# A change to a kernel

A Trainium2 kernel in raw Bass. Each change is traced through the code before it is run; then its result is given, and at the end why.

## The inputs

From the reference program:

~~~python
D_MODEL = 2048
BATCH = 1
SEQ = 128
DEPTH = 1
DEC_BATCH = 1
DEC_SEQ = 256
PAST_LEN = 128
GRID_W = 64
N_HEADS = 16
N_KV_HEADS = 4
HEAD_DIM = D_MODEL // N_HEADS
Q_WIDTH = N_HEADS * HEAD_DIM
KV_WIDTH = N_KV_HEADS * HEAD_DIM
HY_WIDTH = D_MODEL // 2
HY_SHORT_K = 3
HY_EMB_DIM = 33
HY_FILTER_HIDDEN = 64
HY_FAST_DECAY = 0.3
HY_SLOW_DECAY = 1.5
HY_DECAY_TARGET = 1e-2
N_BRANCH = 2
IN_WIDTH = Q_WIDTH + 2 * KV_WIDTH + 3 * HY_WIDTH + N_BRANCH * D_MODEL
N_EXPERTS = 16
EXPERT_FF = D_MODEL // 2
CAPACITY_FACTOR = 2
Q_BLOCK = 128
ROPE_THETA = 10000.0
NORM_EPS = 1e-6
kernel_name = 'hybrid_diffusion_attn_hyena_ec_step'
~~~

The reference program's inputs, by name, type and shape:

~~~text
x_prompt: float32 [1, 128, 2048]
x_sample: float32 [1, 256, 2048]
cache_k_ctx: float32 [1, 1, 128, 4, 128]
cache_v_ctx: float32 [1, 1, 128, 4, 128]
c: float32 [1, 2048]
c_ctx: float32 [2048]
w_ada: float32 [1, 2048, 12288]
b_ada: float32 [1, 12288]
g_pre_mix: float32 [1, 2048]
g_post_mix: float32 [1, 2048]
g_pre_ffn: float32 [1, 2048]
g_post_ffn: float32 [1, 2048]
w_in: float32 [1, 2048, 10240]
q_norm_g: float32 [1, 128]
k_norm_g: float32 [1, 128]
w_attn_o: float32 [1, 2048, 2048]
hy_conv_w: float32 [1, 3, 3072]
hy_conv_b: float32 [1, 3072]
hy_f1_w: float32 [1, 33, 64]
hy_f1_b: float32 [1, 64]
hy_sin_freq: float32 [1, 64]
hy_f2_w: float32 [1, 64, 64]
hy_f2_b: float32 [1, 64]
hy_f3_w: float32 [1, 64, 2048]
hy_skip: float32 [1, 1024]
w_hy_o: float32 [1, 1024, 2048]
w_out: float32 [1, 2048, 2048]
w_router: float32 [1, 2048, 16]
w_exp_gate: float32 [1, 16, 2048, 1024]
w_exp_up: float32 [1, 16, 2048, 1024]
w_exp_down: float32 [1, 16, 1024, 2048]
~~~

## The kernel

This version passes the check below. Parts that the changes do not touch are left out, as marked.

~~~python
from contextlib import ExitStack
import math
import numpy as np
import concourse.bass as bass
from concourse import mybir
F32 = mybir.dt.float32
ALU = mybir.AluOpType
ACT = mybir.ActivationFunctionType
AX_X = mybir.AxisListType.X
ds = bass.ds
P = 128
D = 2048
KT = D // P
NC_ = 512
HK = 8
TC, TL = 128, 256
T = TC + TL
MT = T // P
SEG = ((0, TC), (TC, T))
NH, NKV, HD = 16, 4, 128
GRP = NH // NKV
KVW = NKV * HD
HYW = D // 2
# ... lines 24 to 26 left out
FF = D // 2
CAPC, CAPL = 2 * TC // NE, 2 * TL // NE
# ... lines 29 to 31 left out
HF = 64
HE = 33
# ... lines 34 to 39 left out
ADA_A = 8
# ... lines 41 to 43 left out
SHIFT1, SCALE1, GATE1, SHIFT2, SCALE2, GATE2 = range(6)
C_COND, C_BADA, C_GPRE1, C_GPOST1, C_GPRE2, C_GPOST2, C_CW, C_CB, C_SKIP = 0, 32, 128, 144, 160, 176, 192, 264, 288
N_COLS = 296
T_ID, T_SEL2, T_SEL16, T_SLOT = 0, 128, 130, 146
N_TABS = 178
def paired(k):
    return slice(2 * P * (k // 2) + k % 2, 2 * P * (k // 2 + 1), 2)
def build(nc, x_prompt, x_sample, cache_k, cache_v, cols, w_ada, w_in, qk_g, w_attn_o, f1_w, f_vec, f2_w,
# ... lines 52 to 54 left out
    with ctx:
        def sb(name, n):
            return ctx.enter_context(nc.sbuf_tensor(name, [P, n], F32))
        def sem(name):
            return ctx.enter_context(nc.semaphore(name))
        def view(t, off, *dims):
            n = int(np.prod(dims))
            v = t[:, off:off + n]
            if len(dims) == 1:
                return v
            names = "abcd"[:len(dims)]
            return v.rearrange(f"p ({' '.join(names)}) -> p {' '.join(names)}",
                               **{k: d for k, d in zip(names[1:], dims[1:])})
        ring_t = sb("ring", 4 * HK * NC_)
        RA, RB, RC = sb("RA", MT * D), sb("RB", MT * D), sb("RC", MT * D)
        RE, RF, RG = sb("RE", 2 * MT * D), sb("RF", 3072), sb("RG", 2048)
        KC = sb("KC", N_COLS + N_TABS)
        MODS = sb("MODS", 192 + 64 + 64)
        SM = sb("SM", 136)
        ring = view(ring_t, 0, 4, HK, NC_)
# ... lines 75 to 77 left out
        ident = KC[:, N_COLS + T_ID:N_COLS + T_ID + P]
# ... lines 79 to 81 left out
        mod = view(MODS, 0, 96, 2)
        amp = view(MODS, 192, 2, KT, 2)
        gout = view(MODS, 256, 2, KT, 2)
        spec = view(RA, 0, 3, 2, HYW)
# ... lines 86 to 89 left out
        hT = view(RB, 0, KT, T)
        scat = view(RB, 0, NE // 2, T)
        ye = view(RB, 3072, 4, NC_)
        xn = view(RC, 0, MT, D)
        Z = view(RC, 0, 3, 2, NC_)
        dft_t = view(RC, 3072, 2560)
        fwd_l, fwd_c = view(RC, 3072, 2, 2, TL), view(RC, 4096, 2, TC)
        inv_l, inv_c = view(RC, 4352, 2, 2, TL), view(RC, 5376, 2, TC)
        rope_t = view(RC, 5632, 2, 2, HD)
        mixT = view(RC, 0, KT, T)
        selG = view(RC, 0, MT, NE // 2, P)
# ... lines 101 to 112 stand in the diff
        qN = [view(t, off, 4, MT, HD) for t, off in q_at]
        kcN, vcN = view(RE, 10752, KVW), view(RE, 11264, KVW)
        mix = view(RE, 0, MT, D)
        wr_amp = view(RE, 6144, 2, KT, 32)
# ... lines 117 to 123 left out
        sq_scr = view(RF, 0, D)
# ... lines 125 to 130 left out
        hTe = view(RF, 1152, HK, SLOTS)
        hTe_last = view(RF, 2048, HK, SLOTS)
        rowbuf = view(RG, 0, NC_)
        condS = view(RG, 512, KT, 32)
# ... lines 135 to 140 stand in the diff
        wr = view(RG, 0, KT, 32)
        ones = view(RG, 512, P)
        diag = view(RF, 2048, 2, NC_)
        lgr = view(RG, 512, T)
# ... lines 145 to 149 left out
        ss = view(SM, 0, 12)
        neghalf = view(SM, 124, 12)
        rstd = view(SM, 24, 12)
# ... lines 153 to 157 left out
        aff = view(SM, 60, MT, NE)
        vsel = view(SM, 0, MT, NE)
        smx = view(SM, 108, MT)
        m8 = view(SM, 112, 8)
# ... lines 162 to 168 stand in the diff
            return PS[p0:p1, b, off:off + n]
        landed = [sem(f"landed{j}") for j in range(4)]
        blocks_used = sem("blocks_used")
        hy_tile, qkv_tile, gate_tile, proj_tile, wo_tile = (
            sem(n) for n in ("hy_tile", "qkv_tile", "gate_tile", "proj_tile", "wo_tile"))
# ... lines 174 to 185 stand in the diff
        u_ready, u_tr, u_cp, u_dft, z_ready, z_inv, yh_done = (
            sem(n) for n in ("u_ready", "u_tr", "u_cp", "u_dft", "z_ready", "z_inv", "yh_done"))
        qkv_raw, q_ms, q_rstd, qk_done, v_done, rope_done = (
            sem(n) for n in ("qkv_raw", "q_ms", "q_rstd", "qk_done", "v_done", "rope_done"))
        at_trk, at_kT, at_trq, at_qT, at_s, at_max, at_exp, at_norm, at_trp, at_pa, at_pb, at_o, at_oc = (
            sem(n) for n in ("at_trk", "at_kT", "at_trq", "at_qT", "at_s", "at_max", "at_exp", "at_norm",
                             "at_trp", "at_pa", "at_pb", "at_o", "at_oc"))
        mod2_read, mod3_read = sem("mod2_read"), sem("mod3_read")
        one_ready, ada_used, acc_ready = sem("one_ready"), sem("ada_used"), sem("acc_ready")
        wo_mul, ms2, rstd2, diag_ready, g_bc, g_used = (
            sem(n) for n in ("wo_mul", "ms2", "rstd2", "diag_ready", "g_bc", "g_used"))
        wr_zero, wr_split, b_mm, b_copied = (sem(n) for n in ("wr_zero", "wr_split", "b_mm", "b_copied"))
        res_ready, sumsq3, sumsq_r, ms3, rstd3s, tr2, tr2_v, tr2_a = (
            sem(n) for n in ("res_ready", "sumsq3", "sumsq_r", "ms3", "rstd3s", "tr2", "tr2_v", "tr2_a"))
        lg_mm, lg_cp, lg_nat, lg_sub, lg_exp, aff_ready, aff_tr, v_ready, v_tr, sel_ready, sel2_ready = (
            sem(n) for n in ("lg_mm", "lg_cp", "lg_nat", "lg_sub", "lg_exp", "aff_ready", "aff_tr",
                             "v_ready", "v_tr", "sel_ready", "sel2_ready"))
        gat, gat_lv, gat_ca, gat2, gat2_a = (sem(n) for n in ("gat", "gat_lv", "gat_ca", "gat2", "gat2_a"))
        selg_zero, ye_zero, sg_ready, sg_tr, sg_cp = (
            sem(n) for n in ("selg_zero", "ye_zero", "sg_ready", "sg_tr", "sg_cp"))
        facc_zero, xe_st, sc_st, e_silu, e_h, e_htr, e_hT, e_yc, e_sc, e_acc = (
            sem(n) for n in ("facc_zero", "xe_st", "sc_st", "e_silu", "e_h", "e_htr", "e_hT", "e_yc", "e_sc",
# ... lines 208 to 211 left out
        B_HY = ADA_A // 2
# ... lines 213 to 228 left out
        def block(w, h, c):
            return w[h * HK * P:(h + 1) * HK * P, ds(c * NC_, NC_)].rearrange("(k p) n -> p k n", p=P)
# ... lines 231 to 234 left out
        def _(sp):
            def turn(b, parts):
                for j, (w, h, c) in enumerate(parts):
                    if b is not None:
                        sp.wait_ge(blocks_used, b * 4 + (j - 3))
                    sp.dma_start(ring[:, j], block(w, h, c)).then_inc(landed[j], 16)
# ... lines 241 to 254 stand in the diff
                    sp.wait_ge(ada_used, i * 2 + (h - 1))
# ... lines 256 to 261 stand in the diff
                else:
                    sp.wait_ge(blocks_used, by_pe(n - 4))
            def half_block(n, w, h, c):
                slot_free(n)
                sp.dma_start(ring[:, n % 4], block(w, h, c)).then_inc(landed[n % 4], 16)
            def two_tiles(n, w, c, s):
                slot_free(n)
                sp.dma_start(wide[:, n % 4], columns_of(w, c, s)).then_inc(landed[n % 4], 16)
# ... lines 270 to 291 left out
            def down_quarter(e, c, r):
                rows = e * FF + r * NC_
                return w_down[rows:rows + NC_, c * NC_:(c + 1) * NC_].rearrange("(k p) n -> p k n", p=P)
            def expert(e, first=False):
                for q in range(PIECES):
# ... lines 297 to 306 left out
                    slot = pieces[:, q % 8, :]
# ... lines 308 to 312 left out
            def last_two():
                e = NE - 2
                base = e * RELEASES
                for q in range(2 * PIECES):
# ... lines 317 to 332 left out
                    slot = pieces[:, q % 8, :]
# ... lines 334 to 343 left out
            for m in range(MT):
                sp.wait_ge(y_ready, m + 1)
                dst = y_prompt if m == 0 else y_sample[(m - 1) * P:m * P, :]
                sp.dma_start(dst, res[:, m, :]).then_inc(out_done, 16)
            sp.wait_ge(out_done, 16 * (MT + 2))
        @blk.tensor
        def _(pe):
            mm, trp = nc.tensor.matmul, nc.tensor.transpose
            def ada(b, j0, rows_bank):
                for h in range(2):
                    pe.wait_ge(landed[j0 + h], b * 16 + 16)
                    for k in range(HK):
                        kk, g = h * HK + k, k % 4
                        last = mm(bank(rows_bank, p0=32 * g, p1=32 * g + 32), condS[:, kk, :],
                                  ring[:, j0 + h, k, :], start=kk < 4, stop=kk >= KT - 4)
                    last.then_inc(blocks_used, 1)
            def ada_cols(c, which, n):
                pe.wait_ge(rows_copied, n + 1)
                src = rowbuf if which == 0 else tmp
                for j in range(4):
# ... lines 364 to 379 stand in the diff
                        for k in range(HK):
                            last = mm(bank(c, T), ring[:, h, k, c * P:(c + 1) * P],
                                      hT[:, h * HK + k, :], start=(h == 0 and k == 0),
                                      stop=(h == 1 and k == HK - 1))
# ... lines 384 to 389 stand in the diff
                    for m in range(MT):
                        if h == 0:
                            pe.wait_ge(free, free_at(m))
                        for k in range(HK):
                            last = mm(bank(b0 + m), lhs[:, h * HK + k, m * P:(m + 1) * P],
                                      ring[:, (n + h) % 4, k, :], start=(h == 0 and k == 0),
                                      stop=(h == 1 and k == HK - 1))
                        if m == MT - 1:
                            last.then_inc(blocks_used, 1)
# ... lines 399 to 437 stand in the diff
                    for half in range(2):
                        n = 4 * j + 2 * cs + half
                        if n >= 4:
                            pe.wait_ge(f_spec_a if n % 2 == 0 else f_spec_v, (n - 4) // 2 + 1)
                        hs = slice(half * NC_, (half + 1) * NC_)
                        if j == 0:
                            last = mm(bank(n % 4), fwd_c[:, cs, :], taps[:, 0, hs], start=True, stop=True)
                        else:
                            for t in range(2):
# ... lines 447 to 462 stand in the diff
                for c in range(4):
                    last = trp(bank(b, P, c * P), hyT[:, 2 * HYT + half * 4 + c, m * P:(m + 1) * P], ident)
                last.then_inc(u_tr, 1)
            def u_spectrum(half, j):
                hs = slice(half * NC_, (half + 1) * NC_)
# ... lines 468 to 497 left out
            def beside_qkv(p):
# ... lines 499 to 520 left out
                    u_spectrum(0, 2)
                elif p == 8:
                    pe.wait_ge(u_cp, 5)
                    u_tokens(1, 2, 5)
# ... lines 525 to 530 stand in the diff
                elif p < 16:
                    pe.wait_ge(z_ready, p - 10)
                    u_spectrum(1, p - 13)
                elif p == 16:
# ... lines 535 to 538 left out
                elif p == 24:
                    pe.wait_ge(qk_done, 1)
                    pe.wait_ge(cache_in, 32)
# ... lines 542 to 701 left out
            def gather(k):
# ... lines 703 to 705 left out
                b, kk, n = 4 + k % 2, paired(k), NE1 * CAPL
# ... lines 707 to 709 left out
            def gather_rest(k):
# ... lines 711 to 718 left out
                b, kk, n = 6 + k % 2, paired(k), NE2 * CAPL
# ... lines 720 to 741 left out
            def expert(e, pair=None, first=False, rest=None, gates=False):
# ... lines 743 to 755 left out
                for i in range(KT // 2):
                    landing(2 * i)
                    landing(2 * i + 1)
                    for k in range(2):
                        kk = 2 * i + k
# ... lines 761 to 820 left out
            def last_two():
# ... lines 822 to 824 left out
                def gate_up(d, beside):
                    pe.wait_ge(xe_st, e + d)
                    for i in range(KT // 2):
# ... lines 828 to 830 left out
                        for k in range(2):
                            kk = 2 * i + k
# ... lines 833 to 899 left out
            last_two()
        @blk.scalar
        def _(act):
# ... lines 903 to 941 stand in the diff
                        act.wait_ge(hy_tile, i * 3 + (j + 1))
                    else:
                        act.wait_ge(blocks_used, i * 2 + (4 * B_HY + 2))
                    A(hyT[:, ds(i * 4 + j, 1), :], bank(j, T), ACT.Identity,
                      bias=col[:, ds(i * 4 + (C_CB + j), 1)],
                      scale=col[:, ds(i * 4 + (C_CW + 24 + j), 1)]).then_inc(conv_mid, 1)
            def u_copy(n, b):
                half, m = n // MT, n % MT
                act.wait_ge(u_tr, n + 1)
                A(uN[:, m, half * NC_:(half + 1) * NC_], bank(b), ACT.Copy).then_inc(u_cp, 1)
            def evict(i, m):
                if m < MT - 1:
                    act.wait_ge(qkv_tile, 2 * i + m + 1)
                else:
                    act.wait_ge(blocks_used, by_pe(qkv_at(i) + 1))
                if i < 2:
                    A((kN, vN)[i][:, m, :], bank(m), ACT.Copy).then_inc(qkv_raw, 1)
                else:
                    A(qN[i - 2][:, :, m, :], bank(m).rearrange("p (h d) -> p h d", h=4), ACT.Copy).then_inc(qkv_raw, 1)
# ... lines 961 to 1000 left out
            def exponentials(h):
                act.wait_ge(at_max, h + 1)
                for t, (lo, hi) in enumerate(((0, 384), (384, 768), (768, 896))):
                    src = (bank(B_S[0], 384), bank(B_S[1], 384), bank(B_S[0], TC, 384))[t]
                    A(prob[:, lo:hi], src, ACT.Exp, bias=nb[:, h % 2, t:t + 1], scale=SCALE,
                      accum_out=rs[:, h % 2, t:t + 1])
# ... lines 1007 to 1044 left out
            for q in range(4):
                for m in range(MT):
# ... lines 1047 to 1050 left out
                    A(sq_scr[:, 0:NC_], bank(3 * (q % 2) + m), ACT.Square,
                      accum_out=ss[:, 4 * m + q:4 * m + q + 1]).then_inc(sumsq3, 1)
# ... lines 1053 to 1111 left out
            def last_two():
# ... lines 1113 to 1125 left out
                def squares(c):
                    for m in range(MT):
                        act.wait_ge(e_acc, 3 + 12 * (NE // 2 - 1) + MT * c + m + 1)
                        A(act_s, facc[:, m, c * NC_:(c + 1) * NC_], ACT.Square,
                          accum_out=ss[:, 4 * m + c:4 * m + c + 1]).then_inc(sumsq4, 1)
                        act.drain()
# ... lines 1132 to 1139 left out
        def _(pool):
            g_ = nc.gpsimd
            g_.memset(condS[:, :, :], 0.0).then_inc(cond_ready, 1)
            g_.memset(halves, 0.0)
            pool.drain()
            for c in range(2):
                g_.memset(halves[64 * c:64 * c + 64, c:c + 1], 1.0).then_inc(one_ready, 1)
                pool.drain()
            g_.memset(neghalf, -0.5)
            pool.drain()
            def inv_root(src_sem, n, cols_, done):
# ... lines 1151 to 1156 stand in the diff
                g_.tensor_tensor(rstd, ss, neghalf, ALU.pow).then_inc(q_rstd, 1)
            pool.wait_ge(mod3_read, 1)
            g_.memset(wr[:, :, :], 0.0)
            g_.memset(ones, 1.0).then_inc(wr_zero, 1)
            pool.wait_ge(wr_zero, 1)
            for j in range(2):
                pool.dma_start(wr.rearrange("p (c j) e -> p c j e", j=2)[:, :, j, 0:NE],
                               w_router.rearrange("(c p j) e -> p c j e", p=P, j=2)[:, :, j, :]).then_inc(wr_in, 16)
            for m in range(MT):
                pool.wait_ge(ms2, m + 1)
                g_.tensor_tensor(rstd[:, m:m + 1], smx[:, m:m + 1], neghalf[:, m:m + 1], ALU.pow).then_inc(rstd2, 1)
            pool.wait_ge(ms3, 1)
            g_.tensor_tensor(rstd_r, ss_r, neghalf[:, 0:MT], ALU.pow).then_inc(rstd3s, 1)
            g_.memset(selG[:, :, :, :], 0.0).then_inc(selg_zero, 1)
            pool.wait_ge(lg_mm, MT)
            g_.memset(ye[:, :, :], 0.0).then_inc(ye_zero, 1)
            pool.wait_ge(gat_lv, KT)
            pool.wait_ge(gat_ca, KT)
            def scatter_matrix(p):
                pool.wait_ge(e_sc, p * 12)
                g_.tensor_copy(s_cur, scat[:, ds(p, 1), :].rearrange("p o t -> p (o t)")).then_inc(sc_st, 1)
# ... lines 1178 to 1195 left out
            g_.memset(ones2, 1.0).then_inc(wr_zero, 1)
# ... lines 1197 to 1206 left out
        def _(dve):
            V = nc.vector
            ts_, tt, stt = V.tensor_scalar, V.tensor_tensor, V.scalar_tensor_tensor
            def mean_square(sem_in, n_in, cols_, width, done):
                dve.wait_ge(sem_in, n_in)
# ... lines 1212 to 1219 stand in the diff
                ts_(r, r, MAGIC, None, ALU.subtract)
                for part in (PI_A, PI_B, PI_C):
                    dve.drain()
                    stt(out=a, in0=r, scalar=-part, in1=a, op0=ALU.mult, op1=ALU.add)
# ... lines 1224 to 1238 stand in the diff
                   col[:, C_BADA + lo:C_BADA + hi].unsqueeze(2).to_broadcast([P, hi - lo, 2]), ALU.add)
                dve.drain()
            def gains(dst, part, gain, add, times=None):
                stt(out=dst, in0=mod[:, part * KT:(part + 1) * KT, :], scalar=add if times is None else times,
                    in1=col[:, gain:gain + KT].unsqueeze(2).to_broadcast([P, KT, 2]),
                    op0=ALU.add if times is None else ALU.mult, op1=ALU.mult)
            def modulate_a(i):
                dve.wait_ge(cols_done, 2 * i + 2)
                for part in (SHIFT1, SCALE1):
                    lo = part * KT + 4 * i
                    last = tt(mod[:, lo:lo + 4, :], PS[:, 6, 2 * lo:2 * lo + 8].rearrange("p (a c) -> p a c", c=2),
                              col[:, C_BADA + lo:C_BADA + lo + 4].unsqueeze(2).to_broadcast([P, 4, 2]), ALU.add)
                last.then_inc(mod1_read, 1)
                dve.drain()
                stt(out=amp[:, 0, 4 * i:4 * i + 4, :], in0=mod[:, SCALE1 * KT + 4 * i:SCALE1 * KT + 4 * i + 4, :],
                    scalar=1.0, in1=col[:, C_GPRE1 + 4 * i:C_GPRE1 + 4 * i + 4].unsqueeze(2).to_broadcast([P, 4, 2]),
                    op0=ALU.add, op1=ALU.mult)
# ... lines 1256 to 1286 stand in the diff
            def outer_taps(i):
                for j in range(4):
                    dve.wait_ge(conv_mid, i * 4 + (j + 1))
                    for tap in range(2):
                        w = col[:, ds(i * 4 + (C_CW + 48 * tap + j), 1)]
                        for lo, hi in SEG:
                            a, b = (lo + 1, hi) if tap == 0 else (lo, hi - 1)
                            o = -1 if tap == 0 else 1
                            last = stt(out=hyT[:, ds(i * 4 + j, 1), a:b].rearrange("p o t -> p (o t)"),
                                       in0=bank(j, b - a, a + o), scalar=w,
                                       in1=hyT[:, ds(i * 4 + j, 1), a:b].rearrange("p o t -> p (o t)"),
                                       op0=ALU.mult, op1=ALU.add)
                        if tap == 0:
                            dve.drain()
                    last.then_inc(conv_free, 1)
            def gated_input(half):
# ... lines 1303 to 1332 stand in the diff
            ada_load(13, N_QKV - 2)
            outer_taps(5)
            gated_input(1)
            def product(half, j):
                hs = slice(half * NC_, (half + 1) * NC_)
                dve.wait_ge(u_dft, 3 * half + j + 1)
# ... lines 1339 to 1351 left out
                tt(Z[:, j, 1, :], Z[:, j, 1, :], tmp, ALU.add).then_inc(z_ready, 1)
# ... lines 1353 to 1695 left out
def tables():
# ... lines 1697 to 1703 left out
    def dft(L):
# ... lines 1705 to 1714 left out
    def positions(L):
# ... lines 1716 to 1721 left out
        lo, hi = math.log(1e-2) / 1.5, math.log(1e-2) / 0.3
# ... lines 1723 to 1727 left out
    decay = np.concatenate([dc, dl]).reshape(MT, P, HYW)
    half = HD // 2
# ... lines 1730 to 1738 left out
def kernel(**inputs):
# ... lines 1740 to 1744 left out
    def pairs(v):
        return np.asarray(v).reshape(-1, P, 2).transpose(0, 2, 1).reshape(-1, P).T
    b_ada = a["b_ada"].reshape(-1)
    cols = np.ascontiguousarray(np.concatenate([
# ... lines 1749 to 1762 stand in the diff
        ("tabs", tabs), ("dft", dft), ("zfeat", zfeat), ("decay", decay), ("rope", rope),
    ]
    outs = [("y_prompt", (TC, D)), ("y_sample", (TL, D)), ("state_k", (TC, KVW)), ("state_v", (TC, KVW))]
    nc = bacc.Bacc("TRN2", target_bir_lowering=False, num_devices=1)
# ... lines 1767 to 1776 left out
~~~

## The check

Each version is built for the chip and then run in the instruction-level simulator with its race detector on. The run must end, and the outputs must be finite and agree with the reference within bounds. A version can fail by a data race, a semaphore race, a deadlock, NaN or inf, wrong values, a read of memory that it has not written, or a refusal by the build. The simulator fills memory that was never written with NaN and refuses most reads of bytes that still belong to an earlier tile. The race detector takes semaphore waits and drains, with what follows from them, as order. Queue order serves between TensorE's matmuls and transposes, except in the row-tile case below; on another engine it does not order a compute instruction's write after an earlier compute instruction's read, whatever the distance. It also counts as data races, when nothing orders them, two engines on one PSUM bank and 32-partition quadrant, reads included; two matmuls from different row tiles of one tiling mode into one bank and quadrant; and two Pool instructions in which different Q7 cores both read or both write the same 16 partitions, the cores being counted from each operand's start partition. A wait on an engine's compute instruction covers its earlier compute instructions. Most reads of SBUF or PSUM bytes last written under another tensor's name are refused, padding included.

## Change 1, to the kernel above

~~~diff
--- before.py
+++ after.py
@@ -101,12 +101,14 @@
         facc = view(RC, 0, MT, D)
         hN = view(RE, 0, MT, D)
         dec = view(RE, 6144, MT, HYW)
-        f3 = view(RE, 9216, D)
+        f3 = view(RE, 9216, HYW)
+        f1 = view(RE, 10240, P)
+        f2 = view(RE, 10368, P)
         zf = view(RE, 11264, T)
-        f1 = view(RE, 11648, HF)
-        f2 = view(RE, 11712, HF)
         fv = view(RE, 11776, 3)
         hyT = view(RE, 0, 3 * HYT, T)
+        first_a, first_b = view(RC, 0, 6, NC_), view(RF, 0, 2, NC_)
+        first_c = view(RE, 9216, 4, NC_)
         uN = view(RE, 9216, MT, HYW)
         kN, vN = view(RE, 3072, MT, KVW), view(RE, 4608, MT, KVW)
         q_at = ((RF, 0), (RE, 6144), (RE, 7680), (RE, 9216))
@@ -135,6 +137,7 @@
         arg, rnd = view(RE, 11792, T), view(RF, 2048, T)
         tmp = view(RG, 1024, NC_)
         acc_c = [view(RG, 0, NC_), view(RG, NC_, NC_)]
+        acc_b = [view(RG, 2 * NC_, NC_), view(RG, 3 * NC_, NC_)]
         cond = view(SM, 60, KT, 2)
         halves = SM[:, 122:124]
         rot = view(RG, 1536, 2, 2, HD)
@@ -162,7 +165,7 @@
         rstd_r, ss_r = view(SM, 48, MT), view(SM, 51, MT)
         PS = ctx.enter_context(nc.psum_tensor("PS", [P, 8, 512], F32))
         F0, F1, B_Q, B_S, B_P, B_O = 3, 4, 5, (0, 1), (2, 7), 6
-        B_T = (0, 1, 6, 7)
+        B_T, B_TR1 = (0, 1, 6, 7), (4, 5, 7)
         B_DOWN = ((2, 3), (0, 1), (2, 3), (0, 1))
         A0, A1 = (3, 5), (4, 0)
         def bank(b, n=512, off=0, p0=0, p1=P):
@@ -174,12 +177,14 @@
         gate_read, mixed = sem("gate_read"), sem("mixed")
         piece_in = [sem(f"piece_in{j}") for j in range(8)]
         piece_used, gu_done, down_done = sem("piece_used"), sem("gu_done"), sem("down_done")
-        small_in, x_in, filt_in, taps_in, dft_in, qk_in, cache_in, xres_in, wr_in = (
-            sem(n) for n in ("small_in", "x_in", "filt_in", "taps_in", "dft_in", "qk_in", "cache_in", "xres_in", "wr_in"))
+        small_in, x_in, xs_in, filt_in, f3_in, dec_in, dft_in, inv_in, qk_in, cache_in, xres_in, wr_in = (
+            sem(n) for n in ("small_in", "x_in", "xs_in", "filt_in", "f3_in", "dec_in", "dft_in", "inv_in", "qk_in",
+                             "cache_in", "xres_in", "wr_in"))
+        first_in, third_in, hT_ready = sem("first_in"), sem("third_in"), sem("hT_ready")
         out_done = sem("out_done")
         cond_ready, rows_copied, cols_done = sem("cond_ready"), sem("rows_copied"), sem("cols_done")
-        sumsq1, ms1, rstd1, xn1 = sem("sumsq1"), sem("ms1"), sem("rstd1"), sem("xn1")
-        tr1, tr1_copied = sem("tr1"), sem("tr1_copied")
+        sumsq1, ms1, rstd1, xn1, xn1_a = (sem(n) for n in ("sumsq1", "ms1", "rstd1", "xn1", "xn1_a"))
+        tr1, tr1_v, tr1_a, f_rev0 = sem("tr1"), sem("tr1_v"), sem("tr1_a"), sem("f_rev0")
         f_mm, f_arg, f_sin, f_taps, f_tapmm = (sem(n) for n in ("f_mm", "f_arg", "f_sin", "f_taps", "f_tapmm"))
         f_sumdiff, f_dft, f_spec_a, f_spec_v = (sem(n) for n in ("f_sumdiff", "f_dft", "f_spec_a", "f_spec_v"))
         mod1_read, conv_free, conv_mid = sem("mod1_read"), sem("conv_free"), sem("conv_mid")
@@ -241,14 +246,31 @@
             sp.dma_start(zf[0:HE, :], zfeat).then_inc(filt_in, 16)
             sp.dma_start(f1[0:HE, :], f1_w).then_inc(filt_in, 16)
             sp.dma_start(f2[0:HF, :], f2_w).then_inc(filt_in, 16)
-            sp.dma_start(fv[0:HF, :], f_vec).then_inc(filt_in, 16)
+            sp.dma_start(fv, f_vec).then_inc(filt_in, 16)
             sp.dma_start(xn[:, 0, :], x_prompt).then_inc(x_in, 16)
-            sp.dma_start(xn[:, 1:3, :], x_sample.rearrange("(m p) d -> p m d", p=P)).then_inc(x_in, 16)
+            sp.dma_start(xn[:, 1:3, :], x_sample.rearrange("(m p) d -> p m d", p=P)).then_inc(xs_in, 16)
+            sp.dma_start(f3, f3_w).then_inc(f3_in, 16)
+            sp.dma_start(dec[:, 0, :], decay[0]).then_inc(dec_in, 16)
+            sp.dma_start(dec[:, 1:3, :], decay[1:3].rearrange("m p d -> p m d")).then_inc(dec_in, 16)
+            def rows_of_first(k0, k1):
+                return w_in[k0 * P:k1 * P, 6 * NC_:7 * NC_].rearrange("(k p) n -> p k n", p=P)
             turn(None, [(w_ada, 0, 0), (w_ada, 1, 0), (w_ada, 0, 4), (w_ada, 1, 4)])
-            with sp.Fori(1, ADA_A // 2) as i:
-                turn(i, [(w_ada, 0, i), (w_ada, 1, i), (w_ada, 0, i + 4), (w_ada, 1, i + 4)])
-            turn(B_HY, [(w_in, 0, 6), (w_in, 1, 6), (w_ada, 0, 8), (w_ada, 1, 8)])
-            with sp.Fori(1, 6) as i:
+            turn(1, [(w_ada, 0, 1), (w_ada, 1, 1), (w_ada, 0, 5), (w_ada, 1, 5)])
+            sp.wait_ge(tr1, KT)
+            sp.dma_start(first_a, rows_of_first(0, 6)).then_inc(first_in, 16)
+            sp.dma_start(first_b, rows_of_first(6, 8)).then_inc(first_in, 16)
+            turn(2, [(w_ada, 0, 2), (w_ada, 1, 2), (w_ada, 0, 6), (w_ada, 1, 6)])
+            sp.wait_ge(f_tapmm, 4 * MT)
+            sp.dma_start(first_c, rows_of_first(8, 12)).then_inc(third_in, 16)
+            turn(3, [(w_ada, 0, 3), (w_ada, 1, 3), (w_ada, 0, 7), (w_ada, 1, 7)])
+            sp.wait_ge(blocks_used, 4 * B_HY - 2)
+            sp.dma_start(ring[:, 1, 0:4, :], rows_of_first(12, 16)).then_inc(landed[1], 16)
+            sp.wait_ge(blocks_used, 4 * B_HY - 3)
+            sp.dma_start(ring[:, 0], block(w_in, 0, 7)).then_inc(landed[0], 16)
+            for h in range(2):
+                sp.wait_ge(blocks_used, 4 * B_HY - 1 + h)
+                sp.dma_start(ring[:, 2 + h], block(w_ada, h, 8)).then_inc(landed[2 + h], 16)
+            def hyena_turn(i):
                 sp.wait_ge(blocks_used, i * 2 + (4 * B_HY - 1))
                 sp.dma_start(ring[:, 0], block(w_in, 0, i + 6)).then_inc(landed[0], 16)
                 for h in range(2):
@@ -256,6 +278,13 @@
                     sp.dma_start(ring[:, 2 + h], block(w_ada, h, i + 8)).then_inc(landed[2 + h], 16)
                 sp.wait_ge(blocks_used, i * 2 + 4 * B_HY)
                 sp.dma_start(ring[:, 1], block(w_in, 1, i + 6)).then_inc(landed[1], 16)
+            for h in range(2):
+                sp.wait_ge(ada_used, 1 + h)
+                sp.dma_start(ring[:, 2 + h], block(w_ada, h, 9)).then_inc(landed[2 + h], 16)
+            sp.wait_ge(blocks_used, 2 + 4 * B_HY)
+            sp.dma_start(ring[:, 1], block(w_in, 1, 7)).then_inc(landed[1], 16)
+            with sp.Fori(2, 6) as i:
+                hyena_turn(i)
             def slot_free(n):
                 if from_ada(n - 4):
                     sp.wait_ge(ada_used, by_dve(n - 4))
@@ -364,16 +393,16 @@
                     last = mm(PS[:, 6, ds(c * 8 + 2 * j, 2)],
                               src[:, j * P:(j + 1) * P], sel2, start=True, stop=True)
                 last.then_inc(cols_done, 1)
-            def ada_sums(b):
+            def ada_sums(b, acc=acc_c):
                 pe.wait_ge(acc_ready, b - 7)
                 for j in range(4):
-                    last = mm(PS[:, 6, ds(b * 8 + 2 * j, 2)], acc_c[0][:, paired(j)], halves, start=True, stop=True)
+                    last = mm(PS[:, 6, ds(b * 8 + 2 * j, 2)], acc[0][:, paired(j)], halves, start=True, stop=True)
                 last.then_inc(cols_done, 1)
             def block_in(n):
-                pe.wait_ge(landed[n % 4], 16 * (n // 4) + 16)
+                pe.wait_ge(landed[n % 4], 16 * (n // 4) + (16 if n % 4 else 0))
             def channels(i):
                 for h in range(2):
-                    pe.wait_ge(landed[h], (i + B_HY) * 16 + 16)
+                    pe.wait_ge(landed[h], (i + B_HY) * 16 + 16 * h)
                     for c in range(4):
                         if h == 0:
                             pe.wait_ge(conv_free, i * 4 + (c + 1))
@@ -384,6 +413,18 @@
                         if h == 1 and c < 3:
                             last.then_inc(hy_tile, 1)
                     last.then_inc(blocks_used, 1)
+            def first_channels(c, k0, k1):
+                for k in range(k0, k1):
+                    if k < 6:
+                        w = first_a[:, k, :]
+                    elif k < 8:
+                        w = first_b[:, k - 6, :]
+                    elif k < 12:
+                        w = first_c[:, k - 8, :]
+                    else:
+                        w = ring[:, 1, k - 12, :]
+                    last = mm(bank(c, T), w[:, c * P:(c + 1) * P], hT[:, k, :], start=k == 0, stop=k == KT - 1)
+                return last
             def tokens(n, b0, lhs, free, free_at, done, then):
                 for h in range(2):
                     block_in(n + h)
@@ -399,39 +440,41 @@
                         elif h == 1:
                             last.then_inc(done, 1)
                         then(h, m)
+            pe.wait_ge(filt_in, 64)
+            mm(bank(0, T), f1[0:HE, :], zf[0:HE, :], start=True, stop=True).then_inc(f_mm, 1)
+            pe.wait_ge(f_sin, 1)
+            mm(bank(6, T), f2[0:HF, :], arg[0:HF, :], start=True, stop=True).then_inc(f_mm, 1)
+            def filter_taps(n0, n1):
+                for n in range(n0, n1):
+                    m, rows, half = n // 4, slice(n % 2 * HF, n % 2 * HF + HF), n % 4 // 2
+                    if n >= 4:
+                        pe.wait_ge(f_taps, n - 3)
+                    mm(bank(n % 4), arg[rows, m * P:(m + 1) * P], f3[rows, half * NC_:(half + 1) * NC_],
+                       start=True, stop=True).then_inc(f_tapmm, 1)
+            pe.wait_ge(f_rev0, 1)
+            pe.wait_ge(f3_in, 16)
+            filter_taps(0, 4)
             pe.wait_ge(small_in, 32)
-            pe.wait_ge(filt_in, 64)
-            mm(bank(0, T, p1=HF), f1[0:HE, :], zf[0:HE, :], start=True, stop=True).then_inc(f_mm, 1)
-            pe.wait_ge(xn1, MT)
+            pe.wait_ge(xn1, 2)
+            pe.wait_ge(xn1_a, 1)
             for k in range(KT):
-                if k >= 3:
-                    pe.wait_ge(tr1_copied, k - 2)
+                if k >= 3 and k % 2:
+                    pe.wait_ge(tr1_v, (k - 3) // 2 + 1)
+                elif k >= 3:
+                    pe.wait_ge(tr1_a, (k - 3) // 2 + 1)
                 for m in range(MT):
-                    last = trp(bank(1 + k % 3, P, m * P), xn[:, m, k * P:(k + 1) * P], ident)
+                    last = trp(bank(B_TR1[k % 3], P, m * P), xn[:, m, k * P:(k + 1) * P], ident)
                 last.then_inc(tr1, 1)
-            pe.wait_ge(f_sin, 1)
-            mm(bank(4, T, p1=HF), f2[0:HF, :], arg[0:HF, :], start=True, stop=True).then_inc(f_mm, 1)
-            def ada_a(i):
-                ada(i, 0, 7)
-                ada(i, 2, 5)
+            def ada_part(i, h):
+                if h == 0:
+                    ada(i, 0, 7)
+                else:
+                    ada(i, 2, 5)
+            def ada_columns(i):
                 if i:
                     pe.wait_ge(mod1_read, i)
                 ada_cols(i, 0, 2 * i)
                 ada_cols(i + 4, 1, 2 * i + 1)
-            pe.wait_ge(cond_ready, 2)
-            ada_a(0)
-            pe.wait_ge(f_sin, 2)
-            pe.wait_ge(taps_in, 48)
-            for m in range(MT):
-                for c in range(4):
-                    n = 4 * m + c
-                    if n >= 4:
-                        pe.wait_ge(f_taps, n - 3)
-                    elif n > 0:
-                        pe.wait_ge(tr1_copied, KT)
-                    mm(bank(n % 4), arg[0:HF, m * P:(m + 1) * P], f3[0:HF, c * NC_:(c + 1) * NC_],
-                       start=True, stop=True).then_inc(f_tapmm, 1)
-            ada_a(1)
             def filter_spectrum(j):
                 for cs in range(2):
                     taps = dec if cs == 0 else hN
@@ -447,16 +490,56 @@
                                 last = mm(bank(n % 4), fwd_l[:, t, cs, (j - 1) * P:j * P], taps[:, 1 + t, hs],
                                           start=t == 0, stop=t == 1)
                         last.then_inc(f_dft, 1)
+            pe.wait_ge(cond_ready, 2)
+            pe.wait_ge(tr1_v, KT // 2)
+            pe.wait_ge(tr1_a, KT // 2)
+            filter_taps(4, 8)
+            ada_part(0, 0)
+            filter_taps(8, 12)
+            ada_part(0, 1)
+            ada_columns(0)
             pe.wait_ge(dft_in, 16)
             pe.wait_ge(f_taps, 12)
             pe.wait_ge(f_sumdiff, 1)
             filter_spectrum(0)
+            ada_part(1, 0)
+            pe.wait_ge(f_sumdiff, MT)
             filter_spectrum(1)
-            ada_a(2)
+            ada_part(1, 1)
             filter_spectrum(2)
-            ada_a(3)
+            ada_columns(1)
+            ada_part(2, 0)
+            pe.wait_ge(first_in, 32)
+            pe.wait_ge(hT_ready, 2)
+            for c in range(4):
+                pe.wait_ge(f_spec_v if c % 2 else f_spec_a, 5 + c // 2)
+                first_channels(c, 0, HK)
+                if c == 0:
+                    ada_part(2, 1)
+                elif c == 1:
+                    ada_columns(2)
+                elif c == 2:
+                    ada_part(3, 0)
+            pe.wait_ge(third_in, 16)
+            pe.wait_ge(hT_ready, 3)
+            for c in range(4):
+                first_channels(c, HK, HK + 4)
+                if c == 1:
+                    ada_part(3, 1)
+                elif c == 2:
+                    ada_columns(3)
+            pe.wait_ge(landed[1], 16 * B_HY + 16)
+            pe.wait_ge(hT_ready, 4)
+            for c in range(4):
+                last = first_channels(c, HK + 4, KT)
+                if c < 3:
+                    last.then_inc(hy_tile, 1)
+            last.then_inc(blocks_used, 2)
             pe.wait_ge(one_ready, 2)
-            with pe.Fori(0, 6) as i:
+            channels(1)
+            ada_sums(8, acc_b)
+            ada_sums(9)
+            with pe.Fori(2, 6) as i:
                 channels(i)
                 ada_sums(i + 8)
             def u_tokens(half, m, b):
@@ -525,6 +608,7 @@
                 elif p == 9:
                     pe.wait_ge(u_cp, 6)
                     pe.wait_ge(z_ready, 3)
+                    pe.wait_ge(inv_in, 16)
                     inverse(0)
                 elif p < 13:
                     inverse(p - 9)
@@ -903,39 +987,52 @@
             A = nc.scalar.activation
             act.dma_start(col, cols).then_inc(small_in, 16)
             act.dma_start(KC[:, N_COLS:N_COLS + N_TABS], tabs).then_inc(small_in, 16)
+            def squares(m):
+                A(sq_scr, xn[:, m, :], ACT.Square, accum_out=ss[:, m:m + 1]).then_inc(sumsq1, 1)
+                act.drain()
+            act.wait_ge(x_in, 16)
+            squares(0)
+            act.wait_ge(f_arg, 1)
+            A(arg, arg, ACT.Sin).then_inc(f_sin, 1)
+            act.wait_ge(xs_in, 16)
+            squares(1)
+            act.wait_ge(f_arg, 2)
+            A(arg, arg, ACT.Sin).then_inc(f_sin, 1)
+            squares(2)
+            act.wait_ge(rstd1, 1)
+            A(xn[:, 0, :], xn[:, 0, :], ACT.Copy, scale=rstd[:, 0:1]).then_inc(xn1_a, 1)
             act.wait_ge(small_in, 32)
             act.wait_ge(cond_ready, 1)
             A(condS[:, :, 0:2], col[:, C_COND:C_COND + 32].rearrange("p (c k) -> p k c", c=2),
               ACT.Silu).then_inc(cond_ready, 1)
             A(cond, col[:, C_COND:C_COND + 32].rearrange("p (c k) -> p k c", c=2), ACT.Silu).then_inc(cond_ready, 1)
-            act.wait_ge(x_in, 32)
-            act.dma_start(f3[0:HF, :], f3_w).then_inc(taps_in, 16)
-            act.dma_start(dec[:, 0, :], decay[0]).then_inc(taps_in, 16)
-            act.dma_start(dec[:, 1:3, :], decay[1:3].rearrange("m p d -> p m d")).then_inc(taps_in, 16)
-            for m in range(MT):
-                A(sq_scr, xn[:, m, :], ACT.Square, accum_out=ss[:, m:m + 1]).then_inc(sumsq1, 1)
-                act.drain()
-            act.wait_ge(f_arg, 1)
-            A(arg[0:HF, :], arg[0:HF, :], ACT.Sin).then_inc(f_sin, 1)
-            act.wait_ge(f_arg, 2)
-            A(arg[0:HF, :], arg[0:HF, :], ACT.Sin).then_inc(f_sin, 1)
-            act.wait_ge(tr1, KT)
-            act.dma_start(dft_t, dft).then_inc(dft_in, 16)
+            for k in range(1, KT, 2):
+                act.wait_ge(tr1, k + 1)
+                A(hT[:, k, :], bank(B_TR1[k % 3], T), ACT.Copy).then_inc(tr1_a, 1)
+            act.dma_start(dft_t[:, 0:1280], dft[:, 0:1280]).then_inc(dft_in, 16)
+            def rows(used, src_bank, dst):
+                act.wait_ge(blocks_used, used)
+                A(dst, bank(src_bank), ACT.Copy).then_inc(rows_copied, 1)
+            def filter_spectrum(j):
+                for n in (4 * j, 4 * j + 2):
+                    act.wait_ge(f_dft, n + 1)
+                    A(spec[:, j, n // 2 % 2, 0:NC_], bank(n % 4), ACT.Copy).then_inc(f_spec_a, 1)
+            rows(2, 7, rowbuf)
+            rows(4, 5, tmp)
+            filter_spectrum(0)
+            act.wait_ge(cols_done, 2)
+            rows(6, 7, rowbuf)
+            filter_spectrum(1)
+            rows(8, 5, tmp)
+            filter_spectrum(2)
+            for i in range(2, 4):
+                act.wait_ge(cols_done, 2 * i)
+                rows(4 * i + 2, 7, rowbuf)
+                rows(4 * i + 4, 5, tmp)
+            act.dma_start(dft_t[:, 1280:2560], dft[:, 1280:2560]).then_inc(inv_in, 16)
             act.dma_start(rope_t[:, :, :, :], rope).then_inc(qk_in, 16)
             act.dma_start(gain_b, qk_g.rearrange("(o a) d -> o (a d)", o=1).to_broadcast([P, 2 * HD])
                           .rearrange("p (a d) -> p a d", a=2)).then_inc(qk_in, 16)
-            def rows(used, src_bank, dst):
-                act.wait_ge(blocks_used, used)
-                A(dst, bank(src_bank), ACT.Copy).then_inc(rows_copied, 1)
-            for i in range(ADA_A // 2):
-                if i:
-                    act.wait_ge(cols_done, i * 2)
-                if i >= 2:
-                    for n in range(*((0, 8, 2) if i == 2 else (8, 12, 2))):
-                        act.wait_ge(f_dft, n + 1)
-                        A(spec[:, n // 4, (n // 2) % 2, 0:NC_], bank(n % 4), ACT.Copy).then_inc(f_spec_a, 1)
-                rows(i * 4 + 2, 7, rowbuf)
-                rows(i * 4 + 4, 5, tmp)
             with act.Fori(0, 6) as i:
                 for j in range(4):
                     if j < 3:
@@ -1151,6 +1248,9 @@
                 pool.wait_ge(src_sem, n)
                 g_.tensor_tensor(rstd[:, 0:cols_], ss[:, 0:cols_], neghalf[:, 0:cols_],
                                  ALU.pow).then_inc(done, 1)
+            pool.wait_ge(f_sin, 2)
+            g_.memset(arg[HF:P, 0:1], 0.0)
+            g_.memset(arg[HF:P, TC:TC + 1], 0.0).then_inc(f_rev0, 1)
             inv_root(ms1, 1, MT, rstd1)
             with pool.Fori(0, 5) as i:
                 pool.wait_ge(q_ms, i + 1)
@@ -1212,8 +1312,8 @@
                 ts_(ss[:, 0:cols_], ss[:, 0:cols_], 1.0 / width, EPS, ALU.mult, ALU.add).then_inc(done, 1)
             def sine_argument(src_bank, bias, n):
                 dve.wait_ge(f_mm, n)
-                a, r = arg[0:HF, :], rnd[0:HF, :]
-                ts_(a, bank(src_bank, T, p1=HF), bias, fv[0:HF, 1:2], ALU.add, ALU.mult)
+                a, r = arg, rnd
+                ts_(a, bank(src_bank, T), bias, fv[:, 1:2], ALU.add, ALU.mult)
                 dve.drain()
                 ts_(r, a, 1.0 / TWO_PI, MAGIC, ALU.mult, ALU.add)
                 dve.drain()
@@ -1224,15 +1324,24 @@
                 dve.drain()
                 ts_(a, a, PI_IN, -PI_IN, ALU.min, ALU.max).then_inc(f_arg, 1)
             dve.wait_ge(filt_in, 64)
-            sine_argument(0, fv[0:HF, 0:1], 1)
+            sine_argument(0, fv[:, 0:1], 1)
+            sine_argument(6, fv[:, 2:3], 2)
             mean_square(sumsq1, MT, MT, D, ms1)
             dve.wait_ge(rstd1, 1)
-            for m in range(MT):
+            for m in range(1, MT):
                 ts_(xn[:, m, :], xn[:, m, :], rstd[:, m:m + 1], None, ALU.mult).then_inc(xn1, 1)
-            for k in range(KT):
+            def filter_taps(n0, n1):
+                for n in range(n0, n1):
+                    m, side, half = n // 4, n % 2, n % 4 // 2
+                    dve.wait_ge(f_tapmm, n + 1)
+                    hs = slice(half * NC_, (half + 1) * NC_)
+                    tt(hN[:, m, side * HYW:(side + 1) * HYW][:, hs], bank(n % 4), dec[:, m, hs], ALU.mult)\
+                        .then_inc(f_taps, 1)
+            dve.wait_ge(dec_in, 32)
+            filter_taps(0, 4)
+            for k in range(0, KT, 2):
                 dve.wait_ge(tr1, k + 1)
-                V.tensor_copy(hT[:, k, :], bank(1 + k % 3, T)).then_inc(tr1_copied, 1)
-            sine_argument(4, fv[0:HF, 2:3], 2)
+                V.tensor_copy(hT[:, k, :], bank(B_TR1[k % 3], T)).then_inc(tr1_v, 1)
             def read_mods(lo, hi, n):
                 dve.wait_ge(cols_done, n)
                 tt(mod[:, lo:hi, :], PS[:, 6, 2 * lo:2 * hi].rearrange("p (a c) -> p a c", c=2),
@@ -1256,31 +1365,25 @@
                 dve.drain()
                 for k in range(4 * i, 4 * i + 4):
                     for c, (lo, hi) in enumerate(SEG):
-                        ts_(hT[:, k, lo:hi], hT[:, k, lo:hi], amp[:, 0, k, c:c + 1],
-                            mod[:, SHIFT1 * KT + k, c:c + 1], ALU.mult, ALU.add)
+                        last = ts_(hT[:, k, lo:hi], hT[:, k, lo:hi], amp[:, 0, k, c:c + 1],
+                                   mod[:, SHIFT1 * KT + k, c:c + 1], ALU.mult, ALU.add)
+                last.then_inc(hT_ready, 1)
+            filter_taps(4, 12)
+            for m in range(MT):
+                dve.drain()
+                tt(dec[:, m, :], hN[:, m, 0:HYW], hN[:, m, HYW:D], ALU.add)
+                dve.drain()
+                tt(hN[:, m, 0:HYW], hN[:, m, 0:HYW], hN[:, m, HYW:D], ALU.subtract).then_inc(f_sumdiff, 1)
+            dve.wait_ge(tr1_a, KT // 2)
             modulate_a(0)
-            dve.wait_ge(taps_in, 48)
-            for n in range(12):
-                m, c = n // 4, n % 4
-                dve.wait_ge(f_tapmm, n + 1)
-                tt(hN[:, m, c * NC_:(c + 1) * NC_], bank(n % 4), dec[:, m, (c % 2) * NC_:(c % 2 + 1) * NC_],
-                   ALU.mult).then_inc(f_taps, 1)
-            dve.drain()
-            V.memset(hN[0:1, 0, HYW:D], 0.0)
-            V.memset(hN[0:1, 1, HYW:D], 0.0)
-            dve.drain()
-            tt(dec[:, :, :], hN[:, :, 0:HYW], hN[:, :, HYW:D], ALU.add)
-            dve.drain()
-            tt(hN[:, :, 0:HYW], hN[:, :, 0:HYW], hN[:, :, HYW:D], ALU.subtract).then_inc(f_sumdiff, 1)
-            modulate_a(1)
-            for n in range(1, 8, 2):
-                dve.wait_ge(f_dft, n + 1)
-                V.tensor_copy(spec[:, n // 4, (n // 2) % 2, NC_:2 * NC_], bank(n % 4)).then_inc(f_spec_v, 1)
-            modulate_a(2)
-            for n in range(9, 12, 2):
-                dve.wait_ge(f_dft, n + 1)
-                V.tensor_copy(spec[:, n // 4, (n // 2) % 2, NC_:2 * NC_], bank(n % 4)).then_inc(f_spec_v, 1)
-            modulate_a(3)
+            def filter_spectrum(j):
+                for n in (4 * j + 1, 4 * j + 3):
+                    dve.wait_ge(f_dft, n + 1)
+                    V.tensor_copy(spec[:, j, n // 2 % 2, NC_:2 * NC_], bank(n % 4)).then_inc(f_spec_v, 1)
+            for j in range(3):
+                filter_spectrum(j)
+            for i in range(1, 4):
+                modulate_a(i)
             dve.drain()
             dve.wait_ge(f_spec_a, 6)
             V.memset(SM[:, 121:122], 0.0).then_inc(conv_free, 4)
@@ -1303,30 +1406,39 @@
                 a, b = HYT + 4 * half, 2 * HYT + 4 * half
                 dve.drain()
                 tt(hyT[:, b:b + 4, :], hyT[:, b:b + 4, :], hyT[:, a:a + 4, :], ALU.mult).then_inc(u_ready, 1)
+            def ada_half(h, slot, load, acc):
+                dve.wait_ge(landed[slot + h], load)
+                for k in range(HK):
+                    kk, w = h * HK + k, ring[:, slot + h, k, :]
+                    for c in range(2):
+                        if kk == 0:
+                            last = ts_(acc[c], w, cond[:, kk, c:c + 1], None, ALU.mult)
+                        else:
+                            last = stt(out=acc[c], in0=w, scalar=cond[:, kk, c:c + 1], in1=acc[c],
+                                       op0=ALU.mult, op1=ALU.add)
+                    if k == HK - 1:
+                        last.then_inc(ada_used, 1)
+                    dve.drain()
+            def ada_fold(acc):
+                tt(acc[0][0:64, :], acc[0][0:64, :], acc[0][64:128, :], ALU.add)
+                dve.drain()
+                tt(acc[0][64:128, :], acc[1][0:64, :], acc[1][64:128, :], ALU.add).then_inc(acc_ready, 1)
             def ada_rows(b, slot, load):
-                dve.wait_ge(cols_done, b)
+                if b is not None:
+                    dve.wait_ge(cols_done, b)
                 for h in range(2):
-                    dve.wait_ge(landed[slot + h], load)
-                    for k in range(HK):
-                        kk, w = h * HK + k, ring[:, slot + h, k, :]
-                        for c in range(2):
-                            if kk == 0:
-                                last = ts_(acc_c[c], w, cond[:, kk, c:c + 1], None, ALU.mult)
-                            else:
-                                last = stt(out=acc_c[c], in0=w, scalar=cond[:, kk, c:c + 1], in1=acc_c[c],
-                                           op0=ALU.mult, op1=ALU.add)
-                        if k == HK - 1:
-                            last.then_inc(ada_used, 1)
-                        if kk < KT - 1:
-                            dve.drain()
-                dve.drain()
-                tt(acc_c[0][0:64, :], acc_c[0][0:64, :], acc_c[0][64:128, :], ALU.add)
-                dve.drain()
-                tt(acc_c[0][64:128, :], acc_c[1][0:64, :], acc_c[1][64:128, :], ALU.add).then_inc(acc_ready, 1)
+                    ada_half(h, slot, load, acc_c)
+                ada_fold(acc_c)
             def ada_load(b, n):
                 ada_rows(b, n % 4, 16 * (n // 4) + 16)
             dve.wait_ge(cond_ready, 3)
-            with dve.Fori(0, 5) as i:
+            ada_half(0, 2, 16 * B_HY + 16, acc_b)
+            outer_taps(0)
+            ada_half(1, 2, 16 * B_HY + 16, acc_b)
+            ada_fold(acc_b)
+            ada_rows(None, 2, 16 * B_HY + 32)
+            outer_taps(1)
+            with dve.Fori(2, 5) as i:
                 ada_rows(i + 8, 2, i * 16 + (16 * B_HY + 16))
                 outer_taps(i)
             gated_input(0)
@@ -1749,14 +1861,16 @@
         columns(a["c_ctx"]), columns(a["c"]), columns(b_ada[:2 * D]), pairs(b_ada[2 * D:]), columns(a["g_pre_mix"]),
         pairs(a["g_post_mix"]), pairs(a["g_pre_ffn"]), pairs(a["g_post_ffn"]),
         columns(a["hy_conv_w"]), columns(a["hy_conv_b"]), columns(a["hy_skip"])], axis=1))
-    f_vec = np.ascontiguousarray(np.concatenate([a["hy_f1_b"], a["hy_sin_freq"], a["hy_f2_b"]]).T)
+    f_vec = np.tile(np.concatenate([a["hy_f1_b"], a["hy_sin_freq"], a["hy_f2_b"]]).T, (2, 1))
+    f3_w = np.concatenate([a["hy_f3_w"][0][:, :HYW], a["hy_f3_w"][0][:, HYW:]])
     tabs, dft, zfeat, decay, rope = tables()
     ins = [
         ("x_prompt", a["x_prompt"][0]), ("x_sample", a["x_sample"][0]),
         ("cache_k", a["cache_k_ctx"].reshape(PAST, KVW)), ("cache_v", a["cache_v_ctx"].reshape(PAST, KVW)),
         ("cols", cols), ("w_ada", a["w_ada"][0]), ("w_in", a["w_in"][0]),
         ("qk_g", np.concatenate([a["q_norm_g"], a["k_norm_g"]])), ("w_attn_o", a["w_attn_o"][0]),
-        ("f1_w", a["hy_f1_w"][0]), ("f_vec", f_vec), ("f2_w", a["hy_f2_w"][0]), ("f3_w", a["hy_f3_w"][0]),
+        ("f1_w", np.tile(a["hy_f1_w"][0], (1, 2))), ("f_vec", f_vec), ("f2_w", np.tile(a["hy_f2_w"][0], (1, 2))),
+        ("f3_w", f3_w),
         ("w_hy_o", a["w_hy_o"][0]), ("w_out", a["w_out"][0]), ("w_router", a["w_router"][0]),
         ("w_gate", a["w_exp_gate"].reshape(NE * D, FF)), ("w_up", a["w_exp_up"].reshape(NE * D, FF)),
         ("w_down", a["w_exp_down"].reshape(NE * FF, D)),
~~~

### Trace

1. Hunks in order.
- Views: `f3` shrinks to RE 9216..10240, `f1` 10240, `f2` 10368 (128 wide); new `first_a` RC 0..3072, `first_b` RF 0..1024, `first_c` RE 9216..11264.
- `acc_b` RG 1024..2048.
- `B_TR1 = (4, 5, 7)`.
- New semaphores `xs_in, f3_in, dec_in, inv_in, first_in, third_in, hT_ready, xn1_a, tr1_v, tr1_a, f_rev0`.
- SP: first Hyena block split over `first_a/b/c` and `ring[:, 1]`; `landed[0]` gets one load fewer.
- PE: `block_in` and `channels` counts changed; `first_channels`; filter matmuls in banks 0 and 6; taps by row half; ada interleaved; `inv_in` wait.
- ACT: squares first, odd `hT` copies, `dft` split in two.
- Pool: two memsets on `arg[HF:P]`.
- DVE: 128-partition sines, taps, sum and difference per `m`, `ada_half`/`ada_fold`.
- Host: tiled `f1_w`, `f2_w`, `f_vec`; stacked `f3_w`.

2. Tap matmuls. `rows = slice(n % 2 * HF, ...)`: even n uses partitions 0..63, odd n 64..127, so two row tiles, output `bank(n % 4)`. Can two row tiles write one bank? Banks 0 and 2 get the low tile only, banks 1 and 3 the high tile only. `mm(bank(0, T), f1[0:HE]...)` also starts at partition 0 and is separated from n=0 by `f_sin` and `f_rev0`. Values: row half `side` of `f3` holds columns `side*HYW`, and DVE writes `hN[:, m, side*HYW...]`. Zeroing `arg[HF:P]` columns 0 and 128 zeroes the side-1 output rows that the removed `V.memset(hN[0:1, 0|1, HYW:D])` zeroed. The result is the same.

3. Pool memsets: after `f_sin >= 2`, both cover partitions 64..127 from the same start partition, so the same cores write the same partitions, at different columns. The second one's increment covers the first.

4. Banks early. Bank 6: the f2 matmul, read by `sine_argument(6...)`; the next writer, `ada_columns(0)`, follows `f_rev0`. Transposes k=0..2 use banks 4, 5, 7, untouched before. Reuse at k=3 (odd) waits `tr1_v >= 1`, the copy of k=0; k=4 waits `tr1_a >= 1`, the copy of k=1; k=15 waits `tr1_v >= 7`, k=12. `ada_part(0, ·)` into banks 7 and 5 follows `tr1_v >= 8`, `tr1_a >= 8`. Closed.

5. Deadlock at the start? PE: `f_mm` 1, DVE argument, ACT Sin, `f_mm` 2, DVE, ACT Sin 2, `squares(2)`, `ms1`, Pool memsets then `inv_root`, `rstd1`, `xn1`, `xn1_a`. DVE `filter_taps(0, 4)` needs from PE only its first four taps, issued before the transposes. The chain has no cycle. ACT's `xn[:, 0]` write follows its own `squares(0)` drain.

6. `dft_t[:, 0:1280]` is RC 3072..4352, exactly `fwd_l` and `fwd_c`, inside `xn`. ACT's last wait is `tr1 >= 16` (k=15), so all transposes are done. DVE and ACT writes of `xn` precede those through `xn1`, `xn1_a`. The second half feeds `inverse(0)` behind `inv_in`.

7. `first_a` and `first_b` load after `tr1 >= 16`. `first_b` covers `sq_scr`, whose last early write `squares(2)` reaches `tr1` through `sumsq1`, `ms1`, `rstd1`, `xn1`. `first_c` covers `f3`, `f1`, `f2` and stops at `zf` (11264); `f_tapmm >= 12` covers every PE read of them. `hyT` spans 3*8*384 = 9216 if `HYT` is 8 (left out), below `first_c`.

8. Filter spectrum. `f_sumdiff` now counts per `m`: j=0 reads m=0 and waits 1; j=1 waits 3. The DVE loop drains before each operation. `first_channels(c, 0, 8)` writes bank c: c=0 waits `f_spec_a >= 5` (n=8, bank 0), c=1 `f_spec_v >= 5` (n=9), c=2 `a >= 6` (n=10), c=3 `v >= 6` (n=11). The groups stay open in banks 0..3 while ada uses 5, 6, 7. ACT's first `hyT` write follows `hy_tile`, after all spectrum matmuls read `hN`.

9. Ada rows. `blocks_used` reaches 2, 4, …, 16 in the order of `ada_part`. Bank 7 reuse: `ada_part(1, 0)` follows `ada_columns(0)`, which waited `rows_copied >= 2`. ACT `rows(6, 7, rowbuf)` follows `cols_done >= 2`. Is bank 6 shared by PE and DVE? `ada_columns(i)` waits `mod1_read >= i`. ACT order: `rows(8)` precedes `filter_spectrum(2)`, and PE issues `ada_part(1, 1)` before `filter_spectrum(2)`. DVE `modulate_a(1)` needs `ada_columns(1)`, which precedes PE's `hT_ready >= 2` wait; `hT_ready` 3 and 4 likewise follow `ada_columns(2)` and `(3)`. `modulate_a(0)` waits `tr1_a >= 8`. No cycle.

10. `landed` counts, `B_HY = 4`. Four turns give 64 each. `landed[1]`: 80 for rows 12..16 (PE waits 80), 96 for `block(w_in, 1, 7)`; `channels(1)` h=1 waits 5*16+16 = 96. `landed[0]`: 80 for `block(w_in, 0, 7)`; h=0 waits 80; i=5 waits 144 = 64+5*16. `block_in` drops 16 for slot 0, consistent. Slot frees: ring 1 at 14, ring 0 at 13, rings 2 and 3 at 15 and 16. `first_channels` adds 2, giving 18; SP waits 18 for ring 1. `hyena_turn(2)` waits 19 and 20, the two halves of `channels(1)`. ACT i=0, j=3 waits 18. One increment of 2 jumps 16 to 18; no printed wait names 17.

11. `conv_free`: `channels(1)` waits 5..8: four from the memset, four from `outer_taps(0)`. DVE order: `ada_half(0)`, `outer_taps(0)`, `ada_half(1)`, fold, `ada_rows(None)`, `outer_taps(1)`. `landed[2] >= 96` needs `ada_used >= 1`, met. No cycle.

12. `acc_b` aliases `tmp` (RG 1024..1536) and `rot`; `acc_c` aliases `rowbuf` and `condS`. Does DVE overwrite `tmp` too early? `modulate_a(3)` waited `cols_done >= 8`, the last PE read of `tmp`, `rowbuf` and `condS`. That also replaces the wait dropped with `b=None`. Later `tmp` users on DVE follow `ada_rows(10)`, which waits `cols_done >= 10`, covering `ada_sums(8)` and `(9)`. `ada_sums(8, acc_b)` waits `acc_ready >= 1`, `ada_sums(9)` waits 2, in fold order. Bank 6 readers finished with `hT_ready >= 4`. `ada_rows(None)` after `ada_fold(acc_b)` touches only `acc_c`.

13. `acc_c[0]` reuse: `ada_rows(10)` overwrites it after `cols_done >= 10`; counts are 8 after part A, 9, 10. Correct. Step 12 holds.

14. `ada_fold`: `tt(acc[0][0:64], acc[0][0:64], acc[0][64:128])` has inputs in different quadrants. The Trainium skill, VectorE: DVE Perf Modes, warns of a hang with a later unheld instruction. After the second `tt` of `ada_fold(acc_b)` come a `landed` wait and `ts_(acc_c[0], w...)`, whose output starts in quadrant 0 while the last output started at partition 64, so it is held.

15. `cond` is SM 60..92, written by ACT, read after `cond_ready >= 3`; PE's `cond_ready >= 2` means Pool's memset plus `condS`, ordered by ACT's wait. `rope_t` (RC 5632) and the second `dft` half follow `tr1`. `gain_b`'s location is left out; its DMA now follows `rows(16)`, later than before but ahead of the last `first_channels` stages, after `first_b`'s reads, which precede `ada_part(3, 1)` and so `blocks_used >= 16`. Later writes over `first_c` (among them `uN`, `kcN`) are partly in omitted lines; `uN` follows `u_tr`.

16. Weighing. No printed line yields a fault. The riskiest new accesses are `acc_b` over `tmp`, closed by `dve.wait_ge(cols_done, 2 * i + 2)` at i=3, and `first_c` over `f3`, closed by `sp.wait_ge(f_tapmm, 4 * MT)`. The forecast is a pass, with a data race in the omitted loads as the main residual risk.

Verdict before the run: it passes the check (chance of passing: 66 in 100).

### Result

The version failed with a data race.

~~~text
RaceCondition: Serialization hazard (Pool instruction with Q7 core 0 writing SBUF partitions 64-79 then Pool instruction with Q7 core 4 writing SBUF partitions 64-79): the earlier instruction is Pool instruction #11 and engine Pool is only synchronized with Pool instructions through #9 when the current instruction issues; two Q7 cores both reading, or both writing, the same 16 SBUF partitions at the same time can corrupt data and hang the Pool engine (seen on trn2 hardware). Make the Pool engine wait for the earlier instruction's completion before it issues the current one.
Earlier instruction:
I-6239 :  PL Memset out=[dt.float32@RE_set+798352:[[12288, 64], [1, 1]]] mode=Const constant=0  update:S[f_rev0]++1
Current instruction:
I-6241 :  PL TensorTensor wait:S[ms1]>=1 out=[dt.float32@SM_set+24:[[136, 128], [1, 3]]] in=[dt.float32@SM_set:[[136, 128], [1, 3]], dt.float32@SM_set+124:[[136, 128], [1, 3]]] op=AluOpType.pow  update:S[rstd1]++1
~~~

## Trying a fix

The earlier line, I-6239 (Pool #11), is the change's `g_.memset(arg[HF:P, TC:TC + 1], 0.0).then_inc(f_rev0, 1)`. It starts at partition 64, so core 0 writes 64-79. The current line, I-6241, is `inv_root`'s power into `rstd`: it starts at 0, so core 4 writes 64-79. Its wait on `ms1` comes from DVE's mean square and does not follow `f_rev0`; order reaches only #9, through the drain after `neghalf`. Step 3 compared the two memsets only with each other. Memset #10 has the same start and is equally open. The repair must await Pool's own completion before the power. A wait for `f_rev0` at 1 there covers both memsets and leaves PE's release in place. The printed `halves` memsets, one also starting at 64, already have drains.

~~~diff
--- before.py
+++ after.py
@@ -1252,4 +1252,5 @@
             g_.memset(arg[HF:P, 0:1], 0.0)
             g_.memset(arg[HF:P, TC:TC + 1], 0.0).then_inc(f_rev0, 1)
+            pool.wait_ge(f_rev0, 1)
             inv_root(ms1, 1, MT, rstd1)
             with pool.Fori(0, 5) as i:
~~~

The wait puts both offset memsets before the power and every later Pool instruction. `f_rev0` has one increment, already issued by Pool, and nothing that it needs depends on `rstd1`, so no cycle or count changes. No space is added. The remaining risk is a second fault that the first stop hid, most likely between the moved loads, such as `gain_b` or `first_c`, and users in left-out lines. The printed orders close, so a pass is likelier. Chance of passing: 82 in 100.

The patched version passed the check.

The pass confirms that waiting on `f_rev0` before `inv_root` closes the fault, and it shows no second fault in the simulator; the patched version was not run on a chip. The wait is a cure: it changes the order in which Pool work may run, and keeps both memsets and PE's release. It gives up only the overlap of those memsets with the later Pool work. The forecast's worry about left-out lines was a guess, and the run did not bear it out.

## Why change 1 failed

The check's text decides the case: different Q7 cores, counted from each operand's start partition, may not write the same 16 partitions unordered, even in different tensors. Before the change, `pool.drain()` after the `neghalf` memset stood directly ahead of `inv_root`. The Trainium skill, GPSIMD Engine Reference, says that consecutive Pool instructions are no barrier between cores; on trn2 whether the two cores meet depends on timing.

The trace in hindsight. Step 3 is true of the two memsets: they start at the same partition, so the same cores write the same partitions. It went wrong in stopping there. It never compared them with the next Pool instruction, in `inv_root(ms1, 1, MT, rstd1)`, which covers all 128 partitions from partition 0. Step 5 even listed "Pool memsets then `inv_root`" but tested only for a cycle. The check's rule on counting cores and the `pool.drain()` after each `halves` memset in the printed code showed the gap.

Step 8 holds: PE reads the sums and differences only after its `f_sumdiff` waits, which cover the last subtract. The counts of steps 4, 8 and 10 hold too. Step 16's "No printed line yields a fault" was false.

To carry over. When a change adds or moves a Pool compute instruction, compare the start partitions of its operands with those of the Pool compute instructions before and after it, whatever tensors they touch. Where different cores would both read or both write the same 16 partitions, require a `pool.drain()`, or a wait that follows from the earlier one's completion, between the two.
